# A change to a kernel

A Trainium2 kernel in Tile. Each change is traced through the code before it is run; then its result is given, and at the end why.

## The inputs

From the reference program:

~~~python
D_MODEL = 1024
BATCH = 1
SEQ = 256
DEPTH = 2
DEC_BATCH = 8
DEC_SEQ = 8
PAST_LEN = 2048
PAGE_SIZE = 128
GLA_HEADS = 4
GLA_DK = D_MODEL // 8
GLA_DV = D_MODEL // 4
GLA_GATE_RANK = 16
GLA_GATE_NORM = 16.0
GLA_CHUNK = 64
RWKV_HEAD = 64
RWKV_HEADS = D_MODEL // RWKV_HEAD
RWKV_WIDTH = RWKV_HEADS * RWKV_HEAD
RWKV_DECAY_LORA = 64
RWKV_A_LORA = 64
RWKV_G_LORA = 128
RWKV_GN_EPS = 64e-5
LRU_WIDTH = D_MODEL
LRU_BLOCKS = 8
LRU_BLOCK = LRU_WIDTH // LRU_BLOCKS
LRU_C = 8.0
CONV_W = 4
SSD_INNER = D_MODEL
SSD_HEADDIM = 64
SSD_HEADS = SSD_INNER // SSD_HEADDIM
SSD_GROUPS = 2
SSD_STATE = 128
SSD_CHUNK = 64
SSD_CONV_CH = SSD_INNER + 2 * SSD_GROUPS * SSD_STATE
D_FF = -(-8 * D_MODEL // (3 * 256)) * 256
NORM_EPS = 1e-6
GLA_COLS = 2 * GLA_HEADS * GLA_DK + 2 * GLA_HEADS * GLA_DV + GLA_GATE_RANK
RWKV_COLS = 3 * RWKV_WIDTH + RWKV_DECAY_LORA + RWKV_A_LORA + RWKV_G_LORA
IN0 = GLA_COLS + RWKV_COLS
MIX0 = GLA_HEADS * GLA_DV + RWKV_WIDTH
~~~

The reference program's inputs, by name, type and shape:

~~~text
x_prompt: float32 [1, 256, 1024]
x_sample: float32 [8, 8, 1024]
state_gla: float32 [8, 4, 128, 256]
state_rwkv: float32 [8, 16, 64, 64]
state_rwkv_shift: float32 [8, 3328]
state_lru: float32 [8, 1024]
state_lru_conv: float32 [8, 3, 1024]
state_ssd: float32 [8, 16, 64, 128]
state_ssd_conv: float32 [8, 3, 1536]
w_in0: float32 [1024, 6416]
gla_w_a2: float32 [16, 512]
gla_b_a: float32 [512]
gla_g_norm: float32 [256]
rwkv_mu: float32 [3328]
rwkv_w0: float32 [1024]
rwkv_w2: float32 [64, 1024]
rwkv_a0: float32 [1024]
rwkv_a2: float32 [64, 1024]
rwkv_g2: float32 [128, 1024]
rwkv_k_k: float32 [1024]
rwkv_k_a: float32 [1024]
rwkv_r_k: float32 [16, 64]
rwkv_ln_w: float32 [1024]
rwkv_ln_b: float32 [1024]
w_out0: float32 [2048, 1024]
w_in1: float32 [1024, 4624]
lru_conv_w: float32 [4, 1024]
lru_conv_b: float32 [1024]
lru_w_r: float32 [8, 128, 128]
lru_b_r: float32 [8, 128]
lru_w_i: float32 [8, 128, 128]
lru_b_i: float32 [8, 128]
lru_lambda: float32 [1024]
ssd_conv_w: float32 [4, 1536]
ssd_conv_b: float32 [1536]
ssd_dt_bias: float32 [16]
ssd_a_log: float32 [16]
ssd_d: float32 [16]
ssd_norm_w: float32 [1024]
w_out1: float32 [2048, 1024]
g_mix: float32 [2, 1024]
g_ffn: float32 [2, 1024]
w_ffn_gate: float32 [2, 1024, 2816]
w_ffn_up: float32 [2, 1024, 2816]
w_ffn_down: float32 [2, 2816, 1024]
g_final: float32 [1024]
~~~

## The kernel

This version passes the check below. Parts that the changes do not touch are left out, as marked.

~~~python
import math
from contextlib import ExitStack
import concourse.bass as bass
import concourse.tile as tile
from concourse import mybir
from concourse._compat import with_exitstack
from concourse.masks import make_identity
F32 = mybir.dt.float32
F32R = mybir.dt.float32r
I32 = mybir.dt.int32
AF = mybir.ActivationFunctionType
OP = mybir.AluOpType
AX = mybir.AxisListType
PSUM = bass.MemoryType.PSUM
P = 128
D = 1024
KD = 8
NP_ = 256
NS = 64
NT = 320
NB = 8
DFF = 2816
KF = DFF // P
R0 = 3088
GAMMA = math.exp(-0.5)
LNEXP = "natural_log_exp_and_others"
class Net:
    def __init__(self, ctx, tc, A, O):
        self.ctx, self.tc, self.nc, self.A, self.O = ctx, tc, tc.nc, A, O
        self.n = 0
        self.cst = ctx.enter_context(tc.tile_pool(name="cst", bufs=1))
        self.wp = ctx.enter_context(tc.tile_pool(name="wp", bufs=1))
        self.xp = ctx.enter_context(tc.tile_pool(name="xp", bufs=1))
        self.sp = ctx.enter_context(tc.tile_pool(name="sp", bufs=1))
        self.ps = ctx.enter_context(tc.tile_pool(name="ps", bufs=1, space=PSUM))
        self.dr = ctx.enter_context(tc.tile_pool(name="dr", bufs=1, space=bass.MemoryType.DRAM))
        self.NSP = 8
        self.wide, self.turn, self.nlo = False, 0, 0
        self.dq = self.nc.sync
        self.NACC, self.NMX, self.NBX = self.PS
    def nm(self, s):
        self.n += 1
        return f"{s}_{self.n}"
    def t(self, pool, shape, tag, bufs=1, dt=F32):
        bufs = self.BUFS.get(tag, bufs)
        return pool.tile(list(shape), dt, name=self.nm(tag), tag=tag, bufs=bufs)
    def acc(self):
        self.turn += 1
        return self.bx() if self.wide and self.turn % 5 in (1, 3) else self.t(self.ps, [P, 512], "acc", self.NACC)
    def mx(self):
        return self.t(self.ps, [P, 512], "mx", self.NMX)
    def bx(self):
        return self.t(self.ps, [P, 512], "bx", self.NBX) if self.NBX else self.mx()
    def traced(self):
        return self.nc.cur_bb.bb.instructions
    def after(self, start, ins):
        for i in self.traced()[start:]:
            if i.engine is not None:
                self.tc.add_manual_dep(i, ins.name, mybir.DependencyInfo(
                    mybir.DependencyClass.NoSync, mybir.DependencyReason.DATA), reason="order of the stages")
    def tables(self, name):
        t = self.traced()
        ins = next(i for i in reversed(t) if i.engine == mybir.EngineType.Activation)
        start = len(t)
        self.nc.scalar.preload_act_table_set(name)
        self.after(start, ins)
    def act(self, out, in_, f, scale=1.0, bias=None):
        if bias is None:
            self.nc.scalar.activation(out, in_, f, scale=scale)
        else:
            self.nc.scalar.activation(out, in_, f, scale=scale, bias=bias)
    def tt(self, out, a, b, op, eng=None):
        (eng or self.nc.vector).tensor_tensor(out, a, b, op=op)
    def stt(self, out, a, s, b, op0, op1):
        self.nc.vector.scalar_tensor_tensor(out, a, s, b, op0=op0, op1=op1)
    def mm(self, out, l, r, start=True, stop=True):
        self.nc.tensor.matmul(out, l, r, start=start, stop=stop)
    def tr(self, out, in_):
        k = in_.shape[0]
        self.nc.tensor.transpose(out, in_, self.ident[:k, :k])
    def sel(self, ap, pattern, base, cm, fill=0.0, op=None):
        self.nc.gpsimd.affine_select(out=ap, in_=ap, pattern=pattern, compare_op=op or OP.is_ge,
                                     fill=fill, base=base, channel_multiplier=cm)
# ... lines 84 to 100 left out
    def rows_in(self, out, rows):
        ps = self.mx()
        n = rows.shape[0]
        for r0 in range(0, n, P):
            k = min(P, n - r0)
            s = self.t(self.cst, [P, P], "rows", 3)
            self.dq.dma_start(out=s[:k], in_=rows[r0:r0 + k])
            self.tr(ps[:, r0:r0 + k], s[:k])
        self.nc.vector.tensor_copy(out, ps[:, :n])
    def rows_out(self, cols, *dst):
        n = cols.shape[1]
        for r0 in range(0, n, P):
            k = min(P, n - r0)
            ps = self.mx()
            self.tr(ps[:k, :P], cols[:, r0:r0 + k])
            s = self.t(self.cst, [P, P], "rows", 3)
            self.nc.vector.tensor_copy(s[:k], ps[:k, :P])
            for c0, rows in dst:
                lo, hi = max(r0, c0), min(r0 + k, c0 + rows.shape[0])
                if lo < hi:
                    self.dq.dma_start(out=rows[lo - c0:hi - c0], in_=s[lo - r0:hi - r0])
    def params(self, pool, tag, specs, dq=None):
        nc = self.nc
        rows = sum(s[2] for s in specs)
        raw = self.t(self.cst, [P, P], "rows", 3)
        at, r = {}, 0
# ... lines 127 to 130 left out
        ps = self.mx()
# ... lines 132 to 135 left out
    def spread(self, dst, src):
        self.nc.gpsimd.tensor_copy(dst[:, :, 0:8], src.rearrange("p (b t) -> p b t", t=8))
    def split(self, src, pool=False):
        s = self.t(self.sp, [P, 2, NT], "sp", self.NSP, F32R)
        self.act(s[:, 0, :], src, AF.Copy)
        self.tt(s[:, 1, :], src, s[:, 0, :].bitcast(F32), OP.subtract, self.nc.gpsimd if pool else None)
        return s
    def wraw(self, w, r0, nk, c0, nc_):
        raw = self.t(self.wp, [P, 8, P], "wraw", 3)
        self.nc.sync.dma_start(out=raw[:, :nk, :nc_],
                               in_=w[r0:r0 + nk * P, c0:c0 + nc_].rearrange("(k p) c -> p k c", p=P))
        return raw
    def wload(self, w, r0, nk, c0, nc_):
        raw = self.early.pop(0) if self.early else self.wraw(w, r0, nk, c0, nc_)
        res = []
        for k0 in range(0, nk, 4):
            n = min(4, nk - k0)
            hi, lo = (self.t(self.wp, [P, 4, P], t, 5, F32R)[:, :n, :nc_] for t in ("whi", "wlo"))
            r = raw[:, k0:k0 + n, :nc_]
            self.act(hi, r, AF.Copy)
            self.nlo += 1
            self.tt(lo, r, hi.bitcast(F32), OP.subtract, self.nc.gpsimd if not self.wide and self.nlo % self.PLO == 0 else None)
            res += [(hi[:, k], lo[:, k]) for k in range(n)]
        return res
    def lin(self, acc, w, r0, xs, c0, nc_=P, start=True, stop=True):
        n = len(xs)
        for k0 in range(0, n, 8):
            nk = min(8, n - k0)
            for k, (hi, lo) in enumerate(self.wload(w, r0 + k0 * P, nk, c0, nc_)):
                x = xs[k0 + k]
                a = start and k0 + k == 0
                z = stop and k0 + k == n - 1
                o = acc[:nc_, :NT]
                self.mm(o, hi, x[:, 0, :], a, False)
                self.mm(o, hi, x[:, 1, :], False, False)
                self.mm(o, lo, x[:, 0, :], False, z)
    def rstd(self, sq, n, eps, out):
        ps = self.mx()
        for i, s in enumerate(sq):
            self.mm(ps[:, :NT], self.ones, s, i == 0, i == len(sq) - 1)
        self.act(out, ps[:, :NT], AF.Ln, 1.0 / n, self.eps[eps])
        self.act(out, out, AF.Exp, -0.5)
    def sumsq(self, x, c, tmp, eng=None, tables=LNEXP):
        if c == 0:
            self.sq = []
        self.sq.append(tmp())
        self.act(self.sq[-1], x[:, c, :], AF.Square)
        if 0 < c < KD - 1:
            q = self.sq.pop()
            self.tt(self.sq[0], self.sq[0], q, OP.add, eng or self.nc.gpsimd)
        if c == KD - 2 and tables:
            self.tables(tables)
    def norm_r(self, sq=None):
        r = self.t(self.cst, [P, NT], "nr")
        self.rstd(sq or self.sq, D, 1e-6, r)
        return r
    def norm(self, tmp, x, g, r, room, first, when):
# ... lines 193 to 207 left out
        return h
    def proj(self, h, w, c0, n=P):
        a = self.acc()
        if h.first == 0:
            self.lin(a, w, 0, h.x, c0, n)
            return a[:n, :NT]
        h.first -= 1
        h.calls += 1
        self.lin(a, w, 0, h.raw, c0, n)
        t = h.tmp()[:n]
        self.tt(t, a[:n, :NT], h.r[:n], OP.mult)
        if h.calls == h.when:
            h.x = []
            for c in range(KD):
                y = self.t(self.sp, [P, NT], "hy", 2)
                self.stt(y, h.src[:, c, :], h.g[:, c:c + 1], h.r, OP.mult, OP.mult)
                h.x.append(self.split(y, c % 3 == 2 and not self.wide))
        return t
    def new_x(self):
        return self.t(self.xp, [P, KD, NT], "x")
    def load_x(self, pool):
        nc, A = self.nc, self.A
# ... lines 230 to 232 left out
        for hf in range(2):
# ... lines 234 to 240 left out
    def turn_x(self, raws):
        for c in range(KD):
            ps = self.acc()
            for g in range(3):
                r, n = raws[c // 4 * 3 + g]
                self.tr(ps[:, g * P:g * P + n], r[:n, c % 4 * P:(c % 4 + 1) * P])
            self.nc.vector.tensor_copy(self.x[:, c, :], ps[:, :NT])
    def ffn(self, layer, g, r, last=None, aside=None):
        nc, A = self.nc, self.A
        wg, wu, wd = (A[n][layer] for n in ('w_ffn_gate', 'w_ffn_up', 'w_ffn_down'))
        with self.tc.tile_pool(name=f"ffn{layer}", bufs=1, reuse_waits="tile") as p:
# ... lines 252 to 280 left out
    def out_proj(self, w, chunks, tmp, xd=None):
        for i in range(0, len(chunks), 8):
            xs = []
            for _, c in chunks[i:i + 8]:
                if c.tensor.name.startswith("gd"):
                    t = self.t(self.m0, [P, NT], "go", self.NGO)
                    self.nc.sync.dma_start(out=t, in_=c)
                    c = t
                xs.append(self.split(c))
            if xd is not None:
                self.x = self.new_x()
                self.nc.sync.dma_start(out=self.x, in_=xd)
                xd = None
            for m in range(KD):
                a = self.acc()
                self.lin(a, w, chunks[i][0], xs, m * P)
                self.tt(self.x[:, m, :], self.x[:, m, :], a[:, :NT], OP.add)
                if i + 8 >= len(chunks):
                    self.sumsq(self.x, m, tmp)
        return self.norm_r()
    def final(self, p, g):
        nc, O = self.nc, self.O
# ... lines 303 to 306 left out
        def chunk(c):
            y = self.t(p, [P, NT], "fy", 2)
            self.act(y, self.x[:, c, :], AF.Copy, g[:, c:c + 1])
            z = f.z = self.mx()
            for i, (c0, _) in enumerate(cols):
                self.tr(z[:, i * P:(i + 1) * P], y[:, c0:c0 + P])
            if c < KD - 1:
                nc.vector.tensor_copy(o[:, :, c * P:(c + 1) * P], z[:, :384].rearrange("p (i v) -> p i v", i=3))
# ... lines 315 to 335 left out
    def masks0(self, pool):
# ... lines 337 to 377 left out
        nc.gpsimd.memset(self.rst[:, NP_::8], 0.0)
    def mix_shift(self, acc, ch, dst):
        nc = self.nc
        m = self.prev[ch % 2]
        self.act(dst, acc, AF.Copy, self.omu[:, ch:ch + 1])
        self.act(m[:, 1:NT], acc[:, 0:NT - 1], AF.Copy, self.p0['mu'][:, ch:ch + 1])
        nc.vector.tensor_copy(self.shg[:, :, ch], acc[:, 255:NT:8])
        nc.gpsimd.tensor_copy(m[:, NP_::8], self.shT[:, :, ch])
        self.tt(dst, dst, m, OP.add, nc.gpsimd)
    def layer0(self):
        nc, A, O, tc = self.nc, self.A, self.O, self.tc
        with ExitStack() as cx:
            self.l0 = p = cx.enter_context(tc.tile_pool(name="l0", bufs=1, reuse_waits="tile"))
            self.m0 = cx.enter_context(tc.tile_pool(name="m0", bufs=1, reuse_waits="tile"))
# ... lines 392 to 419 left out
            W = A['w_in0']
# ... lines 421 to 431 left out
            G = self.gla_front(h, W)
# ... lines 433 to 448 left out
    def shift_out(self):
        v = lambda o: o.rearrange("b (c p) -> (b c) p", p=P)
        self.rows_out(self.shg.rearrange("p j c -> p (j c)"), (0, v(self.O[4])), (26, v(self.O[11])))
    PS = 3, 3, 2
    NG0, NGO = 7, 4
    PLO = 99999
    BUFS = {'AR': 2, 'BV': 2, 'wc': 2}
    def f1(self, role, bufs=1):
        return self.t(self.m0, [P, NT], role, bufs)
    def vp(self):
        return self.t(self.m0, [P, 384], "vp", 2)
    def b2(self):
        return self.t(self.m0, [P, 512], "b2", 4)
# ... lines 462 to 491 left out
    def rwkv_back(self, q):
        self.rwkv_sample(q)
        self.rwkv_inverse(q)
        self.rwkv_prompt(q)
        return self.rwkv_norm(q)
    def rwkv_pair(self, q, m, i, h, W, kr, kn):
# ... lines 498 to 504 left out
        for dst, ch in ((r, m), (v, 16 + m)):
# ... lines 506 to 508 left out
        self.dq.dma_start(out=wa[0:64], in_=self.A['rwkv_w2'][:, cs])
        self.dq.dma_start(out=wa[64:128], in_=self.A['rwkv_a2'][:, cs])
# ... lines 511 to 530 left out
        BK = self.t(self.m0, [P, 640], "BK", 2).rearrange("p (c a t) -> p c a t", c=5, a=2)
# ... lines 532 to 576 left out
    def solve(self, U, X, tmp, n):
        nc = self.nc
        r = U.shape[0]
        nc.gpsimd.memset(X, 0.0)
        Xf = X.rearrange("p a b -> p (a b)")
        nc.gpsimd.memset(Xf[:, 0::n + 1], 1.0)
        for i in range(n - 2, -1, -1):
            k = n - 1 - i
            t3 = tmp[:, :k * k].rearrange("p (c j) -> p c j", j=k)
            self.tt(t3, X[:, i + 1:, i + 1:].rearrange("p j c -> p c j"),
                    U[:, i, i + 1:].unsqueeze(1).to_broadcast([r, k, k]), OP.mult)
            nc.vector.tensor_reduce(X[:, i, i + 1:], t3, axis=AX.X, op=OP.add, negate=True)
    def rwkv_inverse_s(self, q):
# ... lines 590 to 592 left out
        U, X, T = t[:32, 512:576], t[:32, 576:640], t[:32, 640:704]
# ... lines 594 to 614 left out
    def rwkv_inverse(self, q):
        nc = self.nc
        A = self.t(self.m0, [P, 512], "UA", 1)
        T = self.t(self.m0, [P, 512], "T", 1)
        U = self.t(self.m0, [P, 16, 16], "U", 1)
        X = self.t(self.m0, [P, 16, 8], "X", 1)
# ... lines 621 to 654 left out
        DT = T[0:64].rearrange("p (h g t) -> p h g t", h=2, g=8)
# ... lines 656 to 704 left out
    def rwkv_sa(self, q, c, R):
        pair = [self.bx(), self.bx()]
        for m in range(2):
            for hh in range(2):
                hs = slice(hh * 64, hh * 64 + 64)
                self.mm(pair[hh][0:64, m * 64:m * 64 + 64], (q.Tt[hs, m, c, :] if c < 4 else q.Ts[hs, m, :]),
                        R[hs, m, :])
        for hh in range(2):
            hs, z = slice(hh * 64, hh * 64 + 64), pair[hh]
            self.act(q.SV[0:64, :, c, hs], z[0:64, :128].rearrange("p (m k) -> p m k", m=2), AF.Copy, -1.0)
    def rwkv_y(self, q, c, S):
        z = self.bx()
        for m in range(2):
            for hh in range(2):
                hs = slice(hh * 64, hh * 64 + 64)
                if S is not None:
                    self.mm(z[hs, m * 64:m * 64 + 64], S[hs, m, :], q.AR[hs, m, c, 1, :], m == 0, False)
        for m in range(2):
            for hh in range(2):
                hs = slice(hh * 64, hh * 64 + 64)
                self.mm(z[hs, m * 64:m * 64 + 64], q.SV[:, m, c, hs], q.G[:, m, c, hh, :], S is None and m == 0, m == 1)
        return z[:, :128].rearrange("p (m t) -> p m t", m=2)
    def rwkv_prompt(self, q):
        nc = self.nc
        S = None
        for c in range(4):
            R = q.BV[:, :, c, :]
            if c:
# ... lines 733 to 737 left out
                R = self.t(self.m0, [P, 2, 64], "rw", 2)
# ... lines 739 to 756 left out
            S = Sn
# ... lines 758 to 762 left out
        self.dq.dma_start(out=self.O[3][0, q.n * 4:q.n * 4 + 4].rearrange("h v k -> v h k"),
                            in_=o.rearrange("v (h k) -> v h k", k=64))
    def rwkv_sample(self, q):
        nc, A, O = self.nc, self.A, self.O
# ... lines 767 to 788 left out
        zz = z[:, :256].rearrange("p (m b a t) -> p m b a t", m=2, b=NB, a=2)
        RT = self.t(self.m0, [P, 2, 64], "rw", 2)
# ... lines 791 to 799 left out
        R = self.t(self.m0, [P, 2, 64], "rw", 2)
# ... lines 801 to 829 left out
    def rwkv_norm(self, q):
        nc, p0 = self.nc, self.p0
        yc, sq = (self.t(self.m0, [P, 2, NT], "fn", 2) for _ in range(2))
        for i in range(2):
            Y = q.BV[:, i].rearrange("p c t -> p (c t)")
# ... lines 835 to 878 left out
    def stack(self, src, first):
        t = self.g1_(F32R)
        v = t[:, :256].rearrange("p (b a t) -> p b a t", b=NB, a=4)
        hi, lo = (v[:, :, 0::2], v[:, :, 1::2]) if first else (v[:, :, 0:2], v[:, :, 2:4])
        s = src[:, NP_:NT].rearrange("p (b t) -> p b t", t=8)
        for a in range(2):
            self.act(hi[:, :, a], s, AF.Copy)
        for a in range(2):
            self.tt(lo[:, :, a], s, hi[:, :, 0].bitcast(F32), OP.subtract)
        return t
    def g1_(self, dt=F32):
        return self.t(self.m0, [P, NT], "gg", self.NG0, dt)
    def gla_front(self, h, W):
        nc, A, O, p0 = self.nc, self.A, self.O, self.p0
# ... lines 893 to 896 left out
        self.dq.dma_start(out=a2, in_=A['gla_w_a2'])
        self.act(al, self.proj(h, W, 2048, 16), AF.Copy)
        b = self.t(self.m0, [P, 4, NT], "gb")
        M = [self.g1_() for _ in range(4)]
# ... lines 901 to 914 left out
    def gla_head(self, i, G, h, W):
        nc, A, O = self.nc, self.A, self.O
# ... lines 917 to 929 left out
        QZ = self.QZ[i % 2]
# ... lines 931 to 938 left out
        PT = self.PT[i % 2]
# ... lines 940 to 961 left out
        ks, ys = self.stack(kc, True), [self.stack(x, False) for x in v]
# ... lines 963 to 973 left out
        S = [None]
# ... lines 975 to 987 left out
        self.dq.dma_start(out=O[2][0, i], in_=S[4])
        o = [self.t(self.m0, [P, NT], "go", self.NGO) for _ in range(2)]
        Z = [self.mx(), self.mx()]
# ... lines 991 to 1064 left out
    def masks1(self, pool):
        nc = self.nc
        self.mk1p, self.mk1s = self.t(pool, [P, 64], "mk1p"), self.t(pool, [64, 64], "mk1s")
        nc.gpsimd.memset(self.mk1p, 1.0)
        nc.gpsimd.memset(self.mk1s, 1.0)
        for b in (0, 64):
            self.sel(self.mk1p[b:b + 64], [[1, 64]], 0, -1)
        self.sel(self.mk1s, [[1, 64]], 0, -1)
        self.sel(self.mk1s.rearrange("p (b t) -> p b t", t=8), [[-8, 8], [0, 8]], 0, 1)
        self.last = []
        for r in (63, 127):
            t = self.t(pool, [P, P], f"last{r}")
            nc.gpsimd.memset(t, 1.0)
            self.sel(t, [[0, P]], -r, 1)
            self.sel(t, [[0, P]], r, -1)
            self.last.append(t)
        m = self.t(pool, [P, 4], "mk32")
        nc.gpsimd.memset(m, 1.0)
# ... lines 1083 to 1090 left out
        nc.vector.tensor_copy(self.idr1, self.ident)
    def g1(self, dt=F32):
        return self.t(self.m1, [P, NT], "g1", self.NG1, dt)
    LS, LM, CP, LC = 0, 0, 0, 0
    TB = 'n'
    CE_, NXP = 0, 3
    XC0, XC1 = 1, 3
    ORD = 's0A4B'
    NG1, NS4, L1F = 10, 13, 4
    def s4(self):
        return self.t(self.m1, [P, 1024], "s4", self.NS4)
    def conv(self, acc, ch, n, w, b, st, out):
        nc = self.nc
        E = self.CE_ and nc.gpsimd or nc.vector
        tap = lambda j: w[:, j * n + ch:j * n + ch + 1]
        v = lambda t, m: t.rearrange("p (b j c) -> p b j c", j=3, c=n)[:, :, :, ch]
        x, y = self.cx[ch % 3], self.t(self.m1, [P, 347], "cy", self.NXP)
        xs, ys = (t[:, 259:].rearrange("p (b t) -> p b t", t=11) for t in (x, y))
        E.tensor_copy(xs[:, :, 0:3], v(st[0], 8))
        self.act(x[:, 3:259], acc[:, 0:NP_], AF.Copy)
        self.act(xs[:, :, 3:], acc[:, NP_:NT].rearrange("p (b t) -> p b t", t=8), AF.Copy)
        after = v(st[1], 9)
        nc.gpsimd.tensor_copy(after[:, 0:8], xs[:, :, 8:])
        nc.gpsimd.tensor_copy(after[:, 8], x[:, 256:259])
        self.act(y[:, :344], x[:, :344], AF.Identity, tap(0), b[:, ch:ch + 1])
        for j in (1, 2):
            self.stt(y[:, :344], x[:, j:j + 344], tap(j), y[:, :344], OP.mult, OP.add)
        self.stt(out[:, :NP_], x[:, 3:259], tap(3), y[:, :NP_], OP.mult, OP.add)
        self.stt(out[:, NP_:].rearrange("p (b t) -> p b t", t=8), xs[:, :, 3:], tap(3), ys[:, :, 0:8], OP.mult, OP.add)
    def conv_states(self, state, n, tag):
        st = self.t(self.l1, [P, 24 * n], tag + "i")
        self.rows_in(st, state.rearrange("b j (c p) -> (b j c) p", p=P))
        return st, self.t(self.l1, [P, 27 * n], tag + "o")
    def conv_out(self, st, n, prompt, sample):
        r = lambda o: o.rearrange("b j (c p) -> (b j c) p", p=P)
        self.rows_out(st[1], (0, r(sample)), (24 * n, r(prompt)))
    def layer1_prep(self, _):
        nc, A, O, tc = self.nc, self.A, self.O, self.tc
        p = self.l1
        rows = lambda n: A[n].rearrange("(n p) -> n p", p=P)
        flat = lambda n: A[n].rearrange("a (n p) -> (a n) p", p=P)
        p1 = self.params(p, "p1", [('lw', flat('lru_conv_w'), 32), ('lb', rows('lru_conv_b'), 8),
                                   ('br', A['lru_b_r'], 8), ('bi', A['lru_b_i'], 8),
                                   ('lam', rows('lru_lambda'), 8)])
        p1.update(self.params(p, "p2", [('sw', flat('ssd_conv_w'), 48), ('sb', rows('ssd_conv_b'), 12),
                                        ('nw', rows('ssd_norm_w'), 8)]))
        self.p1 = p1
        self.masks1(p)
        self.hbr, self.hbi = (self.t(p, [P, 8], n) for n in ("hbr", "hbi"))
        for dst, n in ((self.hbr, 'br'), (self.hbi, 'bi')):
            nc.vector.tensor_scalar(dst, p1[n], 0.5, None, op0=OP.mult)
        nl, pl = self.t(p, [P, 8], "nl"), self.t(p, [P, 8], "pl")
        with tc.tile_pool(name="spl", bufs=1, reuse_waits="tile") as q:
            nc.vector.tensor_scalar(nl, p1['lam'], -1.0, None, op0=OP.mult)
            self.softplus(lambda r, n: self.t(q, [r, n], 'spl', 3), pl, nl)
        nc.vector.tensor_scalar(nl, pl, -4.0, None, op0=OP.mult)
        nc.vector.tensor_scalar(pl, pl, 4.0, None, op0=OP.mult)
        self.nl, self.pl = nl, pl
# ... lines 1149 to 1155 left out
        for hh in range(2):
            self.dq.dma_start(out=self.dcol[hh * 64:hh * 64 + 64],
                                in_=A['ssd_d'].rearrange("(m a) -> a m", a=2)[hh].partition_broadcast(64))
        self.lpad = self.conv_states(A['state_lru_conv'], 8, "lst")
        self.spad = self.conv_states(A['state_ssd_conv'], 12, "sst")
        self.lsT, self.lsg = self.t(p, [P, 8, 8], "lsT"), self.t(p, [P, 9, 8], "lsg")
        self.rows_in(self.lsT.rearrange("p b n -> p (b n)"), A['state_lru'].rearrange("b (n p) -> (b n) p", p=P))
    def layer1(self, r):
        nc, A, O, tc = self.nc, self.A, self.O, self.tc
        with ExitStack() as cx:
            self.m1 = cx.enter_context(tc.tile_pool(name="m1", bufs=1, reuse_waits="tile"))
            room = []
            for _ in range(8):
                room.append(self.t(self.m1, [P, 1024], "s4", self.NS4, F32R)[:, :640].rearrange("p (a t) -> p a t", a=2))
            h = self.norm(self.g1, self.x, self.g['m1'], r, lambda: room.pop(0), self.L1F, self.XC1 + 1)
            self.cx = [self.t(self.m1, [P, 347], f"cx{i}") for i in range(3)]
            for x in self.cx:
                nc.gpsimd.memset(x[:, 0:3], 0.0)
            W = A['w_in1']
            ssd, lru = [], []
            s = self.ssd_dt(h, W)
            for k in self.ORD:
                if k in '04':
                    lru += self.lru_front(int(k), h, W)
                elif k == 's':
                    self.ssd_front(s, h, W)
                else:
                    ssd += self.ssd_back(s, h, W, ("AB".index(k),), lambda n: self.lru_gate(n, lru[n], h, W))
            return self.out_proj(A['w_out1'], [(0, c) for c in lru] + [(1024, c) for c in ssd], self.g1)
    def lru_front(self, n0, h, W):
        nc, A, p1 = self.nc, self.A, self.p1
        E = self.t(self.m1, [P, 4, NT], "lre", 1)
        ai = []
        for k in range(4):
            n = n0 + k
            col = lambda t: t[:, n:n + 1]
            a = self.proj(h, W, 1024 + n * P)
            xc = self.g1()
            self.conv(a, n, 8, p1['lw'], p1['lb'], self.lpad, xc)
            th = []
            for nm_, b in (('lru_w_r', self.hbr), ('lru_w_i', self.hbi)):
                w = self.t(self.m1, [P, P], "lrw", 2)
                self.dq.dma_start(out=w, in_=A[nm_][n])
                z = self.mx()
                self.mm(z[:, :NT], w, xc)
                t = self.g1()
                self.act(t, z[:, :NT], AF.Tanh, 0.5, col(b))
                th.append(t)
            r, i = th
            av, e = self.g1(), E[:, k, :]
            self.act(av, r, AF.Exp, col(self.nl), col(self.nl))
            self.act(r, r, AF.Tanh, col(self.pl), col(self.pl))
            self.act(e, av, AF.Square)
            self.stt(e, e, 1.0, r, OP.add, OP.mult)
            self.stt(i, i, 1.0, xc, OP.add, OP.mult)
            ai.append((av, i))
        self.act(E, E, AF.Sqrt, 0.25)
        res = []
        for k in range(4):
            n = n0 + k
            av, i = ai[k]
            self.tt(i, i, E[:, k, :], OP.mult, nc.gpsimd)
            t8 = self.t(self.m1, [P, 8], "t8", 2)
            self.tt(t8, av[:, NP_::8], self.lsT[:, :, n], OP.mult)
            self.tt(i[:, NP_::8], i[:, NP_::8], t8, OP.add)
            nc.vector.memset(av[:, NP_::8], 0.0)
            hs = self.t(self.l1, [P, NT], "mo", 8)
            nc.vector.tensor_tensor_scan(hs, av, i, 0.0, op0=OP.mult, op1=OP.add)
            nc.vector.tensor_copy(self.lsg[:, :, n], hs[:, 255:NT:8])
            res.append(hs)
        return res
    def lru_gate(self, n, hs, h, W):
        x, s = self.g1(), self.g1()
        self.act(x, self.proj(h, W, n * P), AF.Copy)
        self.act(s, x, AF.Square)
        self.stt(s, s, 1.0 / 0.044715, x, OP.add, OP.mult)
        self.act(s, s, AF.Tanh, 0.044715 * math.sqrt(2.0 / math.pi))
        self.stt(s, s, 1.0, x, OP.add, OP.mult)
        self.stt(hs, s, 0.5, hs, OP.mult, OP.mult)
    def layer1_states(self, _):
        O = self.O
        self.conv_out(self.lpad, 8, O[6], O[13])
        self.conv_out(self.spad, 12, O[8], O[15])
        v = lambda o: o.rearrange("b (n p) -> (b n) p", p=P)
        self.rows_out(self.lsg.rearrange("p j n -> p (j n)"), (0, v(O[5])), (8, v(O[12])))
    def ssd_dt(self, h, W):
        nc, A, O, p1 = self.nc, self.A, self.O, self.p1
        q = type("Ssd", (), {})()
        pl = self.m1
        R = self.t(pl, [96, NT], "R3")
# ... lines 1246 to 1249 left out
        ps = self.mx()
# ... lines 1251 to 1257 left out
        ps = self.mx()
# ... lines 1259 to 1277 left out
        self.dq.dma_start(out=csd.rearrange("c h t -> h c t"), in_=cs.rearrange("h (c t) -> h c t", t=64))
        self.dq.dma_start(out=ecd, in_=ec)
        self.dq.dma_start(out=dwd, in_=dw)
        q.L = [self.s4().rearrange("p (h t) -> p h t", t=64) for _ in range(2)]
        q.Ls = self.s4()[:64].rearrange("p (h t) -> p h t", t=64)
        for c2 in range(2):
            for g in range(2):
                self.dq.dma_start(out=q.L[g][c2 * 64:c2 * 64 + 64].rearrange("p h t -> p (h t)"),
                                    in_=csd[2 * g + c2].rearrange("h t -> (h t)").partition_broadcast(64))
        self.dq.dma_start(out=q.Ls.rearrange("p h t -> p (h t)"),
                            in_=csd[4].rearrange("h t -> (h t)").partition_broadcast(64))
        q.CE, q.DW = self.t(pl, [P, 8, NT], "CE"), self.t(pl, [P, 8, NS], "DW")
        for m in range(8):
            for hh in range(2):
                r = slice(hh * 64, hh * 64 + 64)
                self.dq.dma_start(out=q.CE[r, m, :], in_=ecd[2 * m + hh].partition_broadcast(64))
                self.dq.dma_start(out=q.DW[r, m, :], in_=dwd[2 * m + hh].partition_broadcast(64))
        ps = self.mx()
        for g, n in ((0, P), (1, P), (2, 64)):
            self.tr(ps[:n, g * 96:g * 96 + 96], R[:, g * P:g * P + n])
        TK = self.t(pl, [P, 3, 96], "TK")
        nc.vector.tensor_copy(TK[:, 0:2], ps[:, :192].rearrange("p (g c) -> p g c", g=2))
        nc.vector.tensor_copy(TK[:64, 2], ps[:64, 192:288])
        ps = self.mx()
        for c in range(4):
            self.mm(ps[:, c * 16:c * 16 + 16], self.last[c % 2], TK[:, c // 2, 32:48])
        dec = self.t(pl, [P, 4, 16], "dec")
        self.act(dec, ps[:, :64].rearrange("p (c h) -> p c h", c=4), AF.Exp)
        for x, tk, r in ((q.L[0], TK[:, 0, 32:48], P), (q.L[1], TK[:, 1, 32:48], P), (q.Ls, TK[:64, 2, 32:48], 64)):
            self.tt(x, x, tk.unsqueeze(2).to_broadcast([r, 16, 64]), OP.subtract, self.LS and nc.gpsimd)
            (nc.gpsimd if self.LM else nc.vector).tensor_scalar(x, x, 0.0, None, op0=OP.min)
            self.act(x, x, AF.Exp)
        q.TK, q.dec = TK, dec
        return q
    def ssd_front(self, q, h, W):
        nc, A, O, p1 = self.nc, self.A, self.O, self.p1
        pl, TK, dec = self.m1, q.TK, q.dec
        def silu(ch, pool, tag, bufs):
            a = self.proj(h, W, 3072 + ch * P)
            y = self.g1()
            self.conv(a, ch, 12, p1['sw'], p1['sb'], self.spad, y)
            o = self.t(pool, [P, NT], tag, bufs)
            self.act(o, y, AF.Silu)
            return o
        B, q.C = [], []
        for gr in range(2):
            B.append(silu(8 + gr, pl, "bc", 4))
            q.C.append(silu(10 + gr, pl, "bc", 4))
        for gr in range(2):
            z = self.mx()
            for c in range(4):
                o = slice((c % 2) * 64, (c % 2) * 64 + 64)
                t = slice(c * 64, c * 64 + 64)
                self.mm(z[o, (c // 2) * 64:(c // 2) * 64 + 64], B[gr][:, t], q.C[gr][:, t])
            self.mm(z[0:64, 128:192], B[gr][:, NP_:], q.C[gr][:, NP_:])
            cb = self.g1()
            hs = slice(gr * 8, gr * 8 + 8)
            for g in range(2):
                self.tt(cb[:, g * 64:g * 64 + 64], z[:, g * 64:g * 64 + 64], self.mk1p, OP.mult)
                self.tt(q.L[g][:, hs], q.L[g][:, hs], cb[:, g * 64:g * 64 + 64].unsqueeze(1).to_broadcast([P, 8, 64]),
                        OP.mult, self.LC and nc.gpsimd)
            self.tt(cb[:64, 128:192], z[:64, 128:192], self.mk1s, OP.mult)
            self.tt(q.Ls[:, hs], q.Ls[:, hs], cb[:64, 128:192].unsqueeze(1).to_broadcast([64, 8, 64]), OP.mult,
                    self.LC and nc.gpsimd)
        BT = self.t(pl, [P, 2, 2, P], "BT")
        z = self.mx()
        for gr in range(2):
            for g in range(2):
                self.tr(z[:, (gr * 2 + g) * P:(gr * 2 + g + 1) * P], B[gr][:, g * P:(g + 1) * P])
        self.act(BT, z.rearrange("p (a g s) -> p a g s", a=2, g=2), AF.Copy)
        q.Bx = []
        for gr in range(2):
            s = self.stack1(B[gr][:, NP_:], False)
            z = self.t(self.ps, [P, 512], "mx", self.NMX, F32R)
            for g in range(2):
                nc.tensor.transpose(z[:, g * P:(g + 1) * P], s[:, g * P:(g + 1) * P], self.idr1)
            x = self.t(pl, [P, 2, 4, P], "Bx", 2, F32R)
            b = self.g1()
            self.act(b[:, :256], z[:, :256].bitcast(F32), AF.Copy)
            for g in range(2):
                self.tt(x[:, g], b[:, g * P:(g + 1) * P].unsqueeze(1).to_broadcast([P, 4, P]),
                        self.mk32.unsqueeze(2).to_broadcast([P, 4, P]), OP.mult, nc.gpsimd)
            q.Bx.append(x)
        q.xs = [silu(m, pl, "xs", 8) for m in range(8)]
        q.XD = [self.s4().rearrange("p (h e) -> p h e", e=64) for _ in range(3)]
        XW = [self.s4().rearrange("p (h e) -> p h e", e=64) for _ in range(2)]
        for g, n in ((0, P), (1, P), (2, 64)):
            for hf in range(2):
                z = self.mx()
                for m in range(4):
                    self.tr(z[:n, m * P:(m + 1) * P], q.xs[hf * 4 + m][:, g * P:g * P + n])
                hs = slice(hf * 8, hf * 8 + 8)
                self.tt(q.XD[g][:n, hs], z[:n].rearrange("p (h e) -> p h e", e=64),
                        TK[:n, g, hs].unsqueeze(2).to_broadcast([n, 8, 64]), OP.mult)
                if g < 2:
                    self.tt(XW[g][:, hs], q.XD[g][:, hs],
                            TK[:, g, 64 + hf * 8:72 + hf * 8].unsqueeze(2).to_broadcast([P, 8, 64]), OP.mult,
                            nc.gpsimd)
        q.S = [None]
        for c2 in range(2):
            new = [self.s4().rearrange("p (h e) -> p h e", e=64) for _ in range(2)]
            for gr in range(2):
                pair = [self.mx(), self.mx()]
                hs = slice(gr * 8, gr * 8 + 8)
                for x in range(2):
                    r = slice(x * 64, x * 64 + 64)
                    self.mm(pair[x], BT[r, gr, c2, :], XW[c2][r, hs].rearrange("p h e -> p (h e)"))
                for x in range(2):
                    c, S, zz = 2 * c2 + x, new[x], pair[x].rearrange("p (h e) -> p h e", e=64)
                    if c:
                        old = new[0] if x else q.S[-1]
                        self.tt(S[:, hs], old[:, hs], dec[:, c, hs].unsqueeze(2).to_broadcast([P, 8, 64]), OP.mult,
                                nc.gpsimd)
                        self.tt(S[:, hs], S[:, hs], zz, OP.add)
                    else:
                        self.act(S[:, hs], zz, AF.Copy)
            q.S += new
        S = q.S.pop()
        o = self.s4().rearrange("p (m s) -> p m s", m=8)
        for hf in range(2):
            z = self.mx()
            for m in range(4):
                mm_ = hf * 4 + m
                self.tr(z[:, m * P:(m + 1) * P], S[:, 2 * mm_:2 * mm_ + 2].rearrange("p h e -> p (h e)"))
            self.act(o[:, hf * 4:hf * 4 + 4], z.rearrange("p (m s) -> p m s", m=4), AF.Copy)
        self.dq.dma_start(out=O[7][0].rearrange("(m a) e s -> (a e) m s", a=2), in_=o)
        return q
    def stack1(self, s, first):
        t = self.g1(F32R)
        v = t[:, :256].rearrange("p (b a t) -> p b a t", b=NB, a=4)
        hi, lo = (v[:, :, 0::2], v[:, :, 1::2]) if first else (v[:, :, 0:2], v[:, :, 2:4])
        s = s.rearrange("p (b t) -> p b t", t=8)
        for a in range(2):
            self.act(hi[:, :, a], s, AF.Copy)
        for a in range(2):
            self.tt(lo[:, :, a], s, hi[:, :, 0].bitcast(F32), OP.subtract)
        return t
    def ssd_back(self, q, h, W, groups, aside=None):
        out = []
        for gr in groups:
            ys, ss = [], None
            q.CZ = self.t(self.m1, [P, 8, 32], "cz", 1)
            self.nc.gpsimd.memset(q.CZ, 0.0)
            self.spread(q.CZ, q.C[gr][:, NP_:])
            for m in range(gr * 4, gr * 4 + 4):
                y = self.ssd_pair(q, m, h, W)
                ys.append(y)
                if aside:
                    aside(m)
                sq = self.g1()
                self.act(sq, y, AF.Square)
                if ss is None:
                    ss = sq
                else:
                    self.tt(ss, ss, sq, OP.add, self.nc.gpsimd)
            r = self.g1()
            if 's' in self.TB:
                self.tables(LNEXP)
            self.rstd([ss], 512, 1e-5, r)
            for m, y in zip(range(gr * 4, gr * 4 + 4), ys):
                self.stt(y, y, self.p1['nw'][:, m:m + 1], r, OP.mult, OP.mult)
            out += ys
        return out
    def ssd_pair(self, q, m, h, W):
        nc, A, O = self.nc, self.A, self.O
        gr = m // 4
        N = self.s4().rearrange("p (b s) -> p b s", b=NB)
        self.dq.dma_start(out=N, in_=A['state_ssd'][:, 2 * m:2 * m + 2].rearrange("b a e s -> (a e) b s"))
        T = self.s4().rearrange("p (b s) -> p b s", b=NB)
        for hf in range(2):
            z = self.mx()
            for b in range(4):
                self.tr(z[:, b * P:(b + 1) * P], N[:, hf * 4 + b, :])
            self.act(T[:, hf * 4:hf * 4 + 4], z.rearrange("p (b s) -> p b s", b=4), AF.Copy)
        I = self.mx()
        for c in range(1, 4):
            self.mm(I[:, c * 64:c * 64 + 64], q.S[c][:, 2 * m:2 * m + 2].rearrange("p h e -> p (h e)"),
                    q.C[gr][:, c * 64:c * 64 + 64], c == 1, False)
        z = self.mx()
        for hf in range(2):
            for b in range(4):
                self.mm(z[32 * b:32 * b + 32, hf * P:(hf + 1) * P], q.CZ[:, hf * 4 + b, :], T[:, hf * 4 + b, :],
                        hf == 0, hf == 1)
        yt = self.g1()
        self.act(yt[:, :256], z[:, :256], AF.Copy)
        for hf in range(2):
            c0 = NP_ + hf * 32
            self.mm(I[:, c0:c0 + 32], yt[:, hf * P:(hf + 1) * P], self.pick.rearrange("p b t -> p (b t)"), False, hf == 1)
        E, F = self.mx(), self.mx()
        for hh in range(2):
            o = slice(hh * 64, hh * 64 + 64)
            hd = 2 * m + hh
            for c in range(4):
                r = slice((c % 2) * 64, (c % 2) * 64 + 64)
                self.mm((E, F)[c % 2][o, c * 64:c * 64 + 64], q.XD[c // 2][r, hd, :], q.L[c // 2][r, hd, :])
            self.mm(E[o, NP_:NT], q.XD[2][:64, hd, :], q.Ls[:, hd, :])
        xw = self.g1()
        self.tt(xw[:, :NS], q.xs[m][:, NP_:], q.DW[:, m, :], OP.mult)
        y = q.xs[m]
        t = self.g1()
        self.tt(t[:, 64:NT], I[:, 64:NT], q.CE[:, m, 64:NT], OP.mult)
        d = self.dcol[:, m:m + 1]
        nc.vector.tensor_scalar(y[:, 0:64], q.xs[m][:, 0:64], d, None, op0=OP.mult)
        self.stt(y[:, 64:NT], q.xs[m][:, 64:NT], d, t[:, 64:NT], OP.mult, OP.add)
        v = lambda x, a, n: x[:, :NT].rearrange("p (c t) -> p c t", t=64)[:, a:a + 2 * n - 1:2, :]
        self.tt(v(y, 0, 3), v(y, 0, 3), v(E, 0, 3), OP.add)
        self.tt(v(y, 1, 2), v(y, 1, 2), v(F, 1, 2), OP.add)
# ... lines 1485 to 1488 left out
        st = self.g1(F32R)
# ... lines 1490 to 1497 left out
        self.dq.dma_start(out=O[14][:, 2 * m:2 * m + 2].rearrange("b a e s -> (a e) b s"), in_=N)
# ... lines 1499 to 1504 left out
def body(ctx, tc, A, O):
    n = Net(ctx, tc, A, O)
    with tc.tile_pool(name="xin", bufs=1) as p:
# ... lines 1508 to 1517 left out
    n.l1 = ctx.enter_context(tc.tile_pool(name="l1", bufs=1, reuse_waits="tile"))
# ... lines 1519 to 1521 left out
_INS = ['x_prompt', 'x_sample', 'state_gla', 'state_rwkv', 'state_rwkv_shift', 'state_lru', 'state_lru_conv',
# ... lines 1523 to 1527 left out
_OUTS = [(1, 256, 1024), (8, 8, 1024),
         (1, 4, 128, 256), (1, 16, 64, 64), (1, 3328), (1, 1024), (1, 3, 1024), (1, 16, 64, 128), (1, 3, 1536),
         (8, 4, 128, 256), (8, 16, 64, 64), (8, 3328), (8, 1024), (8, 3, 1024), (8, 16, 64, 128), (8, 3, 1536)]
def kernel(**inputs):
# ... lines 1532 to 1535 left out
    arrays, A, O = {}, {}, []
    for name in _INS:
        a = _np.ascontiguousarray(inputs[name])
        arrays[f"in_{name}_dram"] = a
        A[name] = nc.dram_tensor(f"in_{name}_dram", a.shape, mybir.dt.from_np(a.dtype), kind="ExternalInput").ap()
    for i, shape in enumerate(_OUTS):
        O.append(nc.dram_tensor(f"out_{i}_dram", shape, F32, kind="ExternalOutput").ap())
# ... lines 1543 to 1547 left out
~~~

## The check

Each version is built for the chip and then run in the instruction-level simulator with its race detector on. The run must end, and the outputs must be finite and agree with the reference within bounds. A version can fail by a data race, a semaphore race, a deadlock, NaN or inf, wrong values, a read of memory that it has not written, or a refusal by the build. The simulator fills memory that was never written with NaN and refuses most reads of bytes that still belong to an earlier tile. Tile gives a tile its slot at its first write; tiles of one tag take their slots in the order in which the code first writes them, while other ready work may be reordered; a deadlock over slots is found when the kernel is built.

## Change 1, to the kernel above

~~~diff
--- before.py
+++ after.py
@@ -1095,11 +1095,11 @@
     TB = 'n'
     CE_, NXP = 0, 3
     XC0, XC1 = 1, 3
-    ORD = 's0A4B'
+    ORD = 's0At4B'
     NG1, NS4, L1F = 10, 13, 4
     def s4(self):
         return self.t(self.m1, [P, 1024], "s4", self.NS4)
-    def conv(self, acc, ch, n, w, b, st, out):
+    def conv(self, acc, ch, n, w, b, st, out=None):
         nc = self.nc
         E = self.CE_ and nc.gpsimd or nc.vector
         tap = lambda j: w[:, j * n + ch:j * n + ch + 1]
@@ -1115,6 +1115,9 @@
         self.act(y[:, :344], x[:, :344], AF.Identity, tap(0), b[:, ch:ch + 1])
         for j in (1, 2):
             self.stt(y[:, :344], x[:, j:j + 344], tap(j), y[:, :344], OP.mult, OP.add)
+        if out is None:
+            self.stt(y[:, :344], x[:, 3:347], tap(3), y[:, :344], OP.mult, OP.add)
+            return y[:, :NP_], ys[:, :, 0:8]
         self.stt(out[:, :NP_], x[:, 3:259], tap(3), y[:, :NP_], OP.mult, OP.add)
         self.stt(out[:, NP_:].rearrange("p (b t) -> p b t", t=8), xs[:, :, 3:], tap(3), ys[:, :, 0:8], OP.mult, OP.add)
     def conv_states(self, state, n, tag):
@@ -1179,6 +1182,9 @@
                     lru += self.lru_front(int(k), h, W)
                 elif k == 's':
                     self.ssd_front(s, h, W)
+                    self.ssd_half(s, 0, h, W)
+                elif k == 't':
+                    self.ssd_half(s, 1, h, W)
                 else:
                     ssd += self.ssd_back(s, h, W, ("AB".index(k),), lambda n: self.lru_gate(n, lru[n], h, W))
             return self.out_proj(A['w_out1'], [(0, c) for c in lru] + [(1024, c) for c in ssd], self.g1)
@@ -1309,37 +1315,22 @@
             self.act(x, x, AF.Exp)
         q.TK, q.dec = TK, dec
         return q
+    def ssd_in(self, h, W, ch, pool, tag, bufs):
+        a = self.proj(h, W, 3072 + ch * P)
+        yp, ysm = self.conv(a, ch, 12, self.p1['sw'], self.p1['sb'], self.spad)
+        o = self.t(pool, [P, NT], tag, bufs)
+        self.act(o[:, :NP_], yp, AF.Silu)
+        self.act(o[:, NP_:].rearrange("p (b t) -> p b t", t=8), ysm, AF.Silu)
+        return o
     def ssd_front(self, q, h, W):
-        nc, A, O, p1 = self.nc, self.A, self.O, self.p1
-        pl, TK, dec = self.m1, q.TK, q.dec
-        def silu(ch, pool, tag, bufs):
-            a = self.proj(h, W, 3072 + ch * P)
-            y = self.g1()
-            self.conv(a, ch, 12, p1['sw'], p1['sb'], self.spad, y)
-            o = self.t(pool, [P, NT], tag, bufs)
-            self.act(o, y, AF.Silu)
-            return o
-        B, q.C = [], []
+        nc, pl = self.nc, self.m1
+        silu = lambda *a: self.ssd_in(h, W, *a)
+        q.B, q.C = [], []
+        B = q.B
         for gr in range(2):
             B.append(silu(8 + gr, pl, "bc", 4))
             q.C.append(silu(10 + gr, pl, "bc", 4))
-        for gr in range(2):
-            z = self.mx()
-            for c in range(4):
-                o = slice((c % 2) * 64, (c % 2) * 64 + 64)
-                t = slice(c * 64, c * 64 + 64)
-                self.mm(z[o, (c // 2) * 64:(c // 2) * 64 + 64], B[gr][:, t], q.C[gr][:, t])
-            self.mm(z[0:64, 128:192], B[gr][:, NP_:], q.C[gr][:, NP_:])
-            cb = self.g1()
-            hs = slice(gr * 8, gr * 8 + 8)
-            for g in range(2):
-                self.tt(cb[:, g * 64:g * 64 + 64], z[:, g * 64:g * 64 + 64], self.mk1p, OP.mult)
-                self.tt(q.L[g][:, hs], q.L[g][:, hs], cb[:, g * 64:g * 64 + 64].unsqueeze(1).to_broadcast([P, 8, 64]),
-                        OP.mult, self.LC and nc.gpsimd)
-            self.tt(cb[:64, 128:192], z[:64, 128:192], self.mk1s, OP.mult)
-            self.tt(q.Ls[:, hs], q.Ls[:, hs], cb[:64, 128:192].unsqueeze(1).to_broadcast([64, 8, 64]), OP.mult,
-                    self.LC and nc.gpsimd)
-        BT = self.t(pl, [P, 2, 2, P], "BT")
+        BT = q.BT = self.t(pl, [P, 2, 2, P], "BT")
         z = self.mx()
         for gr in range(2):
             for g in range(2):
@@ -1358,50 +1349,58 @@
                 self.tt(x[:, g], b[:, g * P:(g + 1) * P].unsqueeze(1).to_broadcast([P, 4, P]),
                         self.mk32.unsqueeze(2).to_broadcast([P, 4, P]), OP.mult, nc.gpsimd)
             q.Bx.append(x)
-        q.xs = [silu(m, pl, "xs", 8) for m in range(8)]
-        q.XD = [self.s4().rearrange("p (h e) -> p h e", e=64) for _ in range(3)]
-        XW = [self.s4().rearrange("p (h e) -> p h e", e=64) for _ in range(2)]
+        q.xs = []
+        q.XD, q.S = ([self.s4().rearrange("p (h e) -> p h e", e=64) for _ in range(3)] for _ in range(2))
+    def ssd_half(self, q, gr, h, W):
+        nc, O, TK, dec = self.nc, self.O, q.TK, q.dec
+        hs = slice(gr * 8, gr * 8 + 8)
+        z = self.mx()
+        for c in range(4):
+            o = slice((c % 2) * 64, (c % 2) * 64 + 64)
+            t = slice(c * 64, c * 64 + 64)
+            self.mm(z[o, (c // 2) * 64:(c // 2) * 64 + 64], q.B[gr][:, t], q.C[gr][:, t])
+        self.mm(z[0:64, 128:192], q.B[gr][:, NP_:], q.C[gr][:, NP_:])
+        cb = self.g1()
+        hs = slice(gr * 8, gr * 8 + 8)
+        for g in range(2):
+            self.tt(cb[:, g * 64:g * 64 + 64], z[:, g * 64:g * 64 + 64], self.mk1p, OP.mult)
+            self.tt(q.L[g][:, hs], q.L[g][:, hs], cb[:, g * 64:g * 64 + 64].unsqueeze(1).to_broadcast([P, 8, 64]),
+                    OP.mult, self.LC and nc.gpsimd)
+        self.tt(cb[:64, 128:192], z[:64, 128:192], self.mk1s, OP.mult)
+        self.tt(q.Ls[:, hs], q.Ls[:, hs], cb[:64, 128:192].unsqueeze(1).to_broadcast([64, 8, 64]), OP.mult,
+                self.LC and nc.gpsimd)
+        q.xs += [self.ssd_in(h, W, m, self.m1, "xs", 8) for m in range(gr * 4, gr * 4 + 4)]
+        XW, last = (self.s4().rearrange("p (g h e) -> p g h e", g=2, e=64) for _ in range(2))
+        o = last[:, 1].rearrange("p h e -> p (h e)").rearrange("p (m s) -> p m s", m=4)
+        St = [s[:, hs] for s in q.S] + [last[:, 0]]
         for g, n in ((0, P), (1, P), (2, 64)):
-            for hf in range(2):
-                z = self.mx()
-                for m in range(4):
-                    self.tr(z[:n, m * P:(m + 1) * P], q.xs[hf * 4 + m][:, g * P:g * P + n])
-                hs = slice(hf * 8, hf * 8 + 8)
-                self.tt(q.XD[g][:n, hs], z[:n].rearrange("p (h e) -> p h e", e=64),
-                        TK[:n, g, hs].unsqueeze(2).to_broadcast([n, 8, 64]), OP.mult)
-                if g < 2:
-                    self.tt(XW[g][:, hs], q.XD[g][:, hs],
-                            TK[:, g, 64 + hf * 8:72 + hf * 8].unsqueeze(2).to_broadcast([P, 8, 64]), OP.mult,
-                            nc.gpsimd)
-        q.S = [None]
-        for c2 in range(2):
-            new = [self.s4().rearrange("p (h e) -> p h e", e=64) for _ in range(2)]
-            for gr in range(2):
-                pair = [self.mx(), self.mx()]
-                hs = slice(gr * 8, gr * 8 + 8)
-                for x in range(2):
-                    r = slice(x * 64, x * 64 + 64)
-                    self.mm(pair[x], BT[r, gr, c2, :], XW[c2][r, hs].rearrange("p h e -> p (h e)"))
-                for x in range(2):
-                    c, S, zz = 2 * c2 + x, new[x], pair[x].rearrange("p (h e) -> p h e", e=64)
-                    if c:
-                        old = new[0] if x else q.S[-1]
-                        self.tt(S[:, hs], old[:, hs], dec[:, c, hs].unsqueeze(2).to_broadcast([P, 8, 64]), OP.mult,
-                                nc.gpsimd)
-                        self.tt(S[:, hs], S[:, hs], zz, OP.add)
-                    else:
-                        self.act(S[:, hs], zz, AF.Copy)
-            q.S += new
-        S = q.S.pop()
-        o = self.s4().rearrange("p (m s) -> p m s", m=8)
-        for hf in range(2):
             z = self.mx()
             for m in range(4):
-                mm_ = hf * 4 + m
-                self.tr(z[:, m * P:(m + 1) * P], S[:, 2 * mm_:2 * mm_ + 2].rearrange("p h e -> p (h e)"))
-            self.act(o[:, hf * 4:hf * 4 + 4], z.rearrange("p (m s) -> p m s", m=4), AF.Copy)
-        self.dq.dma_start(out=O[7][0].rearrange("(m a) e s -> (a e) m s", a=2), in_=o)
-        return q
+                self.tr(z[:n, m * P:(m + 1) * P], q.xs[gr * 4 + m][:, g * P:g * P + n])
+            self.tt(q.XD[g][:n, hs], z[:n].rearrange("p (h e) -> p h e", e=64),
+                    TK[:n, g, hs].unsqueeze(2).to_broadcast([n, 8, 64]), OP.mult)
+            if g < 2:
+                self.tt(XW[:, g], q.XD[g][:, hs],
+                        TK[:, g, 64 + gr * 8:72 + gr * 8].unsqueeze(2).to_broadcast([P, 8, 64]), OP.mult, nc.gpsimd)
+        for c2 in range(2):
+            pair = [self.mx(), self.mx()]
+            for x in range(2):
+                r = slice(x * 64, x * 64 + 64)
+                self.mm(pair[x], q.BT[r, gr, c2, :], XW[r, c2].rearrange("p h e -> p (h e)"))
+            for x in range(2):
+                c, zz = 2 * c2 + x, pair[x].rearrange("p (h e) -> p h e", e=64)
+                S = St[c]
+                if c:
+                    self.tt(S, St[c - 1], dec[:, c, hs].unsqueeze(2).to_broadcast([P, 8, 64]), OP.mult,
+                            nc.gpsimd)
+                    self.tt(S, S, zz, OP.add)
+                else:
+                    self.act(S, zz, AF.Copy)
+        z = self.mx()
+        for m in range(4):
+            self.tr(z[:, m * P:(m + 1) * P], last[:, 0, 2 * m:2 * m + 2].rearrange("p h e -> p (h e)"))
+        self.act(o, z.rearrange("p (m s) -> p m s", m=4), AF.Copy)
+        self.dq.dma_start(out=O[7][0][hs].rearrange("(m a) e s -> (a e) m s", a=2), in_=o)
     def stack1(self, s, first):
         t = self.g1(F32R)
         v = t[:, :256].rearrange("p (b a t) -> p b a t", b=NB, a=4)
@@ -1451,7 +1450,7 @@
             self.act(T[:, hf * 4:hf * 4 + 4], z.rearrange("p (b s) -> p b s", b=4), AF.Copy)
         I = self.mx()
         for c in range(1, 4):
-            self.mm(I[:, c * 64:c * 64 + 64], q.S[c][:, 2 * m:2 * m + 2].rearrange("p h e -> p (h e)"),
+            self.mm(I[:, c * 64:c * 64 + 64], q.S[c - 1][:, 2 * m:2 * m + 2].rearrange("p h e -> p (h e)"),
                     q.C[gr][:, c * 64:c * 64 + 64], c == 1, False)
         z = self.mx()
         for hf in range(2):
~~~

### Trace

1. Hunks in order.
 - `ORD` gains `t`: the sequence is s, 0, A, t, 4, B.
 - `conv` gets `out=None`. Without `out` it finishes in place in the `cy` tile and returns two views.
 - `layer1` calls `ssd_half(s, 0, ...)` after `ssd_front`, and `ssd_half(s, 1, ...)` at `t`.
 - `ssd_in` replaces the inner `silu`: no `g1` tile, two Silu activations into the `bc` or `xs` tile.
 - `ssd_front` keeps B, C, `BT` and `Bx`, stores `q.B` and `q.BT`, and creates `q.XD` (3) and `q.S` (3) under tag `s4`.
 - `ssd_half` does the CB product, four `xs`, `XD`, `XW`, the states and the `O[7]` store for one group. It makes two more `s4` tiles, `XW` and `last`.
 - `ssd_pair` indexes `q.S[c - 1]`.

2. `conv` in place: are all bytes it reads written, and are the taps aligned?
 - `x` has columns 0:3 from the memset, 3:259 from the prompt copy, and 259:347 as 8 blocks of 11 (3 state columns, 8 samples). All 347 are written.
 - The Identity writes y[0:344]. The j=1 and j=2 steps add x[1:345] and x[2:346]; the new step adds x[3:347].
 - So y[i] is the sum over j of tap j times x[i+j].
 - For prompt i=0 that is x[0..3], zeros and then the first token; for i=255 it ends at x[258]. The old line used `x[:, 3:259]` with `y[:, :NP_]`, the same sum.
 - For sample b, `ys[:, b, t]` is column 259+11b+t and its last tap is 262+11b+t, which is `xs[:, b, 3+t]`, as in the old line.
 - The largest column read is 259+77+7=343, below 344. Columns 344 to 346 are unwritten, and the view `ys[:, :, 0:8]` excludes them.
 - Columns 256 to 258 mix prompt and state values and are never read.
 - Output and last input have the same pattern here, as in the j loop; the overlap is exact, so no element is overwritten before its own read.

3. Lifetime of `cy` (3 slots): the two Silu activations are now the last readers.
 - The fourth conv's Identity needs the first tile back. Its release depends on Silu calls that precede it in code, on ScalarE, with no dependence on a later conv. No cycle arises.
 - The LRU convs still pass `xc` as `out` and take the old branch.

4. `ssd_in` shapes: `o[:, :NP_]` is [128, 256] from `yp`. `o[:, NP_:]` viewed (b t) with t=8 is [128, 8, 8], from `ysm` [128, 8, 8]. Together they fill all 320 columns.
 - `silu(8 + gr, pl, "bc", 4)` reaches `ssd_in(h, W, ch, pool, tag, bufs)` in the right positions.
 - All operands are fp32 in SBUF, element-aligned.

5. `s4` slots, 13 in all. First writes in code order: 8 `room` tiles, `L[0]`, `L[1]`, `Ls`; then half 0: XD0, XW, XD1, XD2, S0, S1, S2, last; then N, T for each pair of A; half 1: XW, last; then N, T of B.
 - Creating XD and S early takes no slot, since the first write counts.
 - With `room` still held, 8+3=11, plus XD0 and XW gives 13, so XD1 may wait for a `room` release. Parts of `norm` are left out, but `proj` reads `h.raw` only while `h.first` is nonzero, starting at `L1F` = 4. The call in `ssd_dt` and the first B/C calls use these up; all precede XD1 and need nothing from it.
 - Long-lived afterwards: L 2, Ls 1, XD 3, S 3, that is 9. Half 0 adds 2 for 11. `XW` ends with the matmuls and `last` with the `O[7]` DMA.
 - In A, 4 slots are left for N and T, the same as before the change, when L, Ls, XD and three S also made 9. The cut lines of `ssd_pair` are unaltered and had the same remainder.
 - In half 1, XW and last queue behind N and T of pair 3, which end by their own DMA and readers. Nothing in A reads half 1, and A has four slots for N and T, so there is no loop.

6. `g1` slots, 10 in all. `lru_front` peaks at its fourth trip: 3 trips × (av, i) = 6, plus xc, r, i, av = 10. Does any `g1` live across it?
 - Before `0`: `cb` dies in half 0, and the B/C convs no longer take one. Before `4`: A's tiles end inside A, and `cb` of half 1 ends with its `Ls` product.
 - None crosses, so the peak of 10 still fits.

7. Other tags: `bc` has four tiles in four slots, `B[1]` now held until `t` and `C[1]` until B. `xs` has 4+4 tiles in 8 slots. `BT`, `TK` and `dec` are single tiles held longer.
 - `mx` has 3 slots: in `ssd_half` one for CB, one per transpose group, two for `pair`, one at the end. Each is read by code that follows at once; no more than two must be live together.

8. CB for one group: c=0..3 writes rows (c%2)*64 and columns (c//2)*64, so z[0:128, 0:128] is filled. The sample block fills z[0:64, 128:192]. The reads match.
 - These are single complete matmuls, so the cleared `has_written` bits lose no sum: the Trainium skill's PSUM page says that the first-matmul flag clears bits, not data.
 - `hs` is 0:8 for gr=0 and 8:16 for gr=1. Pairs 0..3 in A read hd 0..7, so `L` and `Ls` columns 8:16, still unmultiplied, are not read before `t`. B reads hd 8..15 after it.

9. `XW` as [128, 2, 8, 64]: first trip g=0 writes XD[0][:, hs] from z viewed [128, 8, 64], then XW[:, 0]; g=1 likewise; g=2 writes only XD[2][:64], and `ssd_pair` reads only its first 64 partitions.
 - `TK[:, g, 64 + gr * 8:72 + gr * 8]` is the old index with hf=gr.
 - `mm(pair[x], q.BT[r, gr, c2, :], XW[r, c2]...)` has K=64, M=128, N=512: one bank. Both operands start at partition 0 or 64. x=0 and x=1 are different row tiles, but they write two tiles, thus two banks, which the skill's bank rule requires.
 - GpSimd writes XW and the decay product from SBUF operands only; VectorE does the PSUM reads, one PSUM input each.

10. State recurrence: `St` is [S0, S1, S2, last[:, 0]], the first three sliced by `hs`.
 - c=0: copy into S0. c=1: S0 times dec[1] plus pair[1]. c=2: from S1. c=3: last[:, 0] from S2. The old code chained the same way, with `old = new[0] if x else q.S[-1]`.
 - `ssd_pair` for c=1, 2, 3 formerly read [None, s0, s1, s2][c]; now [S0, S1, S2][c-1]. They are the same states, so the off-by-one suspicion does not hold.
 - Half 1 writes S and XD columns 8:16 after A's reads of columns 0:8: disjoint, and Tile orders any overlap.

11. `O[7]` store: `last[:, 0, 2 * m:2 * m + 2]` is [128, 128], transposed to column block m of z; all 512 columns are written. `o` is last[:, 1] as [128, 4, 128]. `O[7][0][hs]` is [8, 64, 128], viewed with a=2 as [128, 4, 128].
 - The pairs m of gr are heads 8gr+2m+a, matching. The two stores hit disjoint halves of the output and together cover it.

12. Order of projections: `wload` pops `self.early` first, and where that list is filled is left out. The leading calls (dt, 8, 10, 9, 11) are unchanged, and `wraw` has only three slots. The later ones load by their own column.
 - The value of `ssd_front`, no longer returned, is ignored by `layer1`. The body kept in `ssd_front` uses `nc`, `pl`, `B` and `q`, all defined.

13. Weighing: no fault was found in shapes, order, slots or coverage. The riskiest new access is the final Silu read of the in-place `cy` views near its unwritten tail; `ys[:, :, 0:8]`, ending at column 343, closes it. The remaining doubt is slot behaviour involving left-out lines. The forecast is a pass.

Verdict before the run: it passes the check (chance of passing: 91 in 100).

### Result

The version passed the check.

## Why change 1 passed

A near version deadlocked:

~~~text
DeadlockException: Deadlock detected!
Tile cz_2309_11383 (needed by I-11384, InstMemset from kernel.py::1417) is waiting for a slot of tag 'cz' of pool 'm1' (bufs=1); all of that tag's slots are held by cz_2066_10194.
Tile lrw_2264_11202 (needed by I-11203, InstDMACopy from kernel.py::1204) is waiting for a slot of tag 'lrw' of pool 'm1' (bufs=2); all of that tag's slots are held by lrw_2249_11137, lrw_2252_11143.
[cut]
~~~

From that version to this one:

~~~diff
--- before.py
+++ after.py
@@ -1351,5 +1351,5 @@
             q.Bx.append(x)
         q.xs = []
-        q.XD, q.XW, q.S = ([self.s4().rearrange("p (h e) -> p h e", e=64) for _ in range(n)] for n in (3, 2, 4))
+        q.XD, q.S = ([self.s4().rearrange("p (h e) -> p h e", e=64) for _ in range(3)] for _ in range(2))
     def ssd_half(self, q, gr, h, W):
         nc, O, TK, dec = self.nc, self.O, q.TK, q.dec
@@ -1371,4 +1371,7 @@
                 self.LC and nc.gpsimd)
         q.xs += [self.ssd_in(h, W, m, self.m1, "xs", 8) for m in range(gr * 4, gr * 4 + 4)]
+        XW, last = (self.s4().rearrange("p (g h e) -> p g h e", g=2, e=64) for _ in range(2))
+        o = last[:, 1].rearrange("p h e -> p (h e)").rearrange("p (m s) -> p m s", m=4)
+        St = [s[:, hs] for s in q.S] + [last[:, 0]]
         for g, n in ((0, P), (1, P), (2, 64)):
             z = self.mx()
@@ -1378,5 +1381,5 @@
                     TK[:n, g, hs].unsqueeze(2).to_broadcast([n, 8, 64]), OP.mult)
             if g < 2:
-                self.tt(q.XW[g][:, hs], q.XD[g][:, hs],
+                self.tt(XW[:, g], q.XD[g][:, hs],
                         TK[:, g, 64 + gr * 8:72 + gr * 8].unsqueeze(2).to_broadcast([P, 8, 64]), OP.mult, nc.gpsimd)
         for c2 in range(2):
@@ -1384,18 +1387,17 @@
             for x in range(2):
                 r = slice(x * 64, x * 64 + 64)
-                self.mm(pair[x], q.BT[r, gr, c2, :], q.XW[c2][r, hs].rearrange("p h e -> p (h e)"))
+                self.mm(pair[x], q.BT[r, gr, c2, :], XW[r, c2].rearrange("p h e -> p (h e)"))
             for x in range(2):
                 c, zz = 2 * c2 + x, pair[x].rearrange("p (h e) -> p h e", e=64)
-                S = q.S[c]
+                S = St[c]
                 if c:
-                    self.tt(S[:, hs], q.S[c - 1][:, hs], dec[:, c, hs].unsqueeze(2).to_broadcast([P, 8, 64]), OP.mult,
+                    self.tt(S, St[c - 1], dec[:, c, hs].unsqueeze(2).to_broadcast([P, 8, 64]), OP.mult,
                             nc.gpsimd)
-                    self.tt(S[:, hs], S[:, hs], zz, OP.add)
+                    self.tt(S, S, zz, OP.add)
                 else:
-                    self.act(S[:, hs], zz, AF.Copy)
-        o = self.s4()[:, :512].rearrange("p (m s) -> p m s", m=4)
+                    self.act(S, zz, AF.Copy)
         z = self.mx()
         for m in range(4):
-            self.tr(z[:, m * P:(m + 1) * P], q.S[3][:, gr * 8 + 2 * m:gr * 8 + 2 * m + 2].rearrange("p h e -> p (h e)"))
+            self.tr(z[:, m * P:(m + 1) * P], last[:, 0, 2 * m:2 * m + 2].rearrange("p h e -> p (h e)"))
         self.act(o, z.rearrange("p (m s) -> p m s", m=4), AF.Copy)
         self.dq.dma_start(out=O[7][0][hs].rearrange("(m a) e s -> (a e) m s", a=2), in_=o)
~~~

Tag `s4` has 13 slots (`NG1, NS4, L1F = 10, 13, 4`), and group A runs between the two halves, in `'s0At4B'`. Anything half 1 still needs stays held through A.

In this version that is `L` 2, `Ls` 1, `q.XD` 3 and `q.S` 3, nine in all. `XW, last = (self.s4()...` are made anew in each half and end there, so A has four slots for the `N` and `T` of `ssd_pair`.

The near version kept `q.XW` (2) and four `q.S` across both halves: 3+3+2+4 = 12. One slot remained. Half 0's `o` could use it, but the pair's `N` and `T` must both be live, since `T` is filled from transposes of `N`. `T` would wait on slots that half 1 frees, while half 1's `mx` tiles are first written after A's. That is a cycle.

The message's printed lines name no `s4` tile. They show the next `cz` waiting on `cz_2066_10194` and an `lrw` load stuck; likely A's `cz` and later LRU work behind the stalled pair. The section on the check states the rule: slots go at first write, in code order per tag. `XW` and `last` fold two half-width parts into one tile each.

On a chip. No chip run of this version is shown, and a pass in the simulator leaves that open.

The trace in hindsight. Step 5 decided it: it counted nine held `s4` tiles and four left for `N` and `T`, which is the real protection.

Step 9 is false: "VectorE does the PSUM reads". ScalarE reads PSUM too, in `self.act(S, zz, AF.Copy)` and `self.act(o, z.rearrange(...), AF.Copy)`.

Step 13 ranked the `cy` views as the riskiest access, while the near failure points to the `s4` count. Its remaining doubt about slots is settled by this build. Steps 5 and 12 leaned on left-out parts of `norm`, `ssd_dt` and `ssd_pair` and on the left-out lines that fill `self.early`; the pass settles for the simulator that these fit.

To carry over. When a stage is split in two and other work runs between the halves, count the slots of each tag held across the gap, and check that the work between still gets every slot it must hold at once.
